# A change to a kernel

A Trainium2 kernel in raw Bass. Each change is traced through the code before it is run; then its result is given, and at the end why.

## The inputs

From the reference program:

~~~python
D_MODEL = 1024
BATCH = 1
SEQ = 1024
DEPTH = 2
N_META = 16
BLOCK = 128
PAD = BLOCK - N_META
WINDOW = 128
ROPE_THETA = 10000.0
HEAD_DIM = 64
A_HEADS = 4
A_KV_HEADS = 2
A_WIDTH = A_HEADS * HEAD_DIM
B_HEADS = 4
B_QK_DIM = HEAD_DIM
B_V_DIM = 2 * HEAD_DIM
B_WIDTH = B_HEADS * B_V_DIM
C_HEADS = 4
C_DK = HEAD_DIM
C_DV = HEAD_DIM
C_WIDTH = C_HEADS * C_DV
C_CHUNK = 16
D_MIX = A_WIDTH + B_WIDTH + C_WIDTH
IN_SPLITS = (A_WIDTH, A_KV_HEADS * HEAD_DIM, A_KV_HEADS * HEAD_DIM, A_WIDTH,
             2 * B_HEADS * B_QK_DIM, 2 * B_HEADS * B_QK_DIM, B_WIDTH, B_WIDTH,
             C_HEADS * C_DK, C_WIDTH, C_HEADS * C_DK, C_HEADS * C_DK, C_WIDTH)
N_IN = sum(IN_SPLITS)
ALPHA = (2 * DEPTH) ** 0.25
BETA = (8 * DEPTH) ** -0.25
LN_EPS = 1e-5
RMS_EPS = 1e-6
NEG = -1e30
F_MIN = 1e-30
kernel_name = "hymba_style_bidir_hybrid_block"
_drawn_inputs = setup_inputs
def setup_inputs(seed: int = 0) -> dict:
    key = jax.random.key(seed)
    ks = jax.random.split(key, 14)
    nrm = jax.random.normal
    return {
        "x": nrm(ks[0], (BATCH, SEQ, D_MODEL), jnp.float32),
        "meta": nrm(ks[1], (N_META, D_MODEL), jnp.float32),
        "emb_ln_g": 1.0 + 0.02 * nrm(ks[2], (D_MODEL,), jnp.float32),
        "emb_ln_b": 0.02 * nrm(ks[3], (D_MODEL,), jnp.float32),
        "w_in": nrm(ks[4], (DEPTH, D_MODEL, N_IN), jnp.float32) * D_MODEL ** -0.5,
        "w_out": nrm(ks[5], (DEPTH, D_MIX, D_MODEL), jnp.float32) * (D_MIX ** -0.5) * BETA,
        "a_sink": 0.5 * nrm(ks[6], (DEPTH, A_HEADS), jnp.float32),
        "b_lam": 0.1 * nrm(ks[7], (DEPTH, 4, B_QK_DIM), jnp.float32),
        "b_subln_w": 1.0 + 0.02 * nrm(ks[8], (DEPTH, B_WIDTH), jnp.float32),
        "c_lb_logits": 0.5 * nrm(ks[9], (DEPTH, C_HEADS * C_DK), jnp.float32),
        "c_norm_w": 1.0 + 0.02 * nrm(ks[10], (DEPTH, C_WIDTH), jnp.float32),
        "ln_g": 1.0 + 0.02 * nrm(ks[11], (DEPTH, D_MODEL), jnp.float32),
        "ln_b": 0.02 * nrm(ks[12], (DEPTH, D_MODEL), jnp.float32),
    }
def setup_inputs(seed=0):
    import zlib
    import numpy as np
    out = dict(_drawn_inputs(seed))
    spreads = {}
    factors = {'meta': 3.306,
     'a_sink': 64.0,
     'b_subln_w': 23.769,
     'c_lb_logits': 6.551,
     'c_norm_w': 25.026}
    for name, (base, spread) in spreads.items():
        noise = np.random.default_rng([zlib.crc32(name.encode()), seed]).standard_normal(out[name].shape)
        drawn = base * np.exp(spread * noise) if base else spread * noise
        out[name] = __import__('jax').numpy.asarray(drawn.astype(out[name].dtype))
    for name, factor in factors.items():
        out[name] = (out[name] * factor).astype(out[name].dtype)
    return out
~~~

## The kernel

This version passes the check below. Parts that the changes do not touch are left out, as marked.

~~~python
from contextlib import ExitStack
import numpy as np
import concourse.bass as bass
from concourse import mybir
ALU = mybir.AluOpType
ACT = mybir.ActivationFunctionType
F32 = mybir.dt.float32
F32R = mybir.dt.float32r
I32 = mybir.dt.int32
AX = mybir.AxisListType
P = 128
DM = 1024
DEPTH = 2
META = 16
HD = 64
REAL = 8
TILES = REAL + 1
MT = REAL
TOK = REAL * P + META
KT = DM // P
CW = 256
W_LOADS = 2
W_PIECES = 4
PIECE = KT // W_PIECES
# ... lines 25 to 31 left out
LEVELS = 8
HALF = [0] + [2 ** (i - 1) for i in range(1, LEVELS)]
H_ROWS = P // 2
def span(h):
    return TOK if h <= META // 2 else REAL * P
SEG_N = [TOK if h <= META else REAL * P for h in (1, 2, 4, 8, 16, 32, 64, 128)]
SEG_LEN = [n // h for n, h in zip(SEG_N, (1, 2, 4, 8, 16, 32, 64, 128))]
SEG_AT = [sum(SEG_LEN[:i]) for i in range(8)]
SEG_ALL = sum(SEG_LEN)
GROUPS = ["C0", "C1", "A", "B0", "B1", "B2", "B3"]
B_HEADS = ["B0", "B1", "B2", "B3"]
Y_COL = {"A": 0, "B0": 256, "B1": 384, "B2": 512, "B3": 640, "C0": 768, "C1": 896}
Y_WIDTH = {g: 256 if g == "A" else 128 for g in GROUPS}
Y_SLOTS = 4
# ... lines 46 to 51 stand in the diff
    return TILES if l < DEPTH - 1 else REAL
def cols(t):
    return slice(t * P, t * P + rows(t))
def numbered(keys):
    return {k: i + 1 for i, k in enumerate(keys)}
def chunk_list():
    def c_qf(p):
        return [(QC + P * p, P), (ZF + P * p, P)]
# ... lines 60 to 62 left out
    for p in range(2):
# ... lines 64 to 66 left out
        out.append((g, "vg", [(IC + P * p, P), (GC + P * p, P)]))
        if p == 0:
            out += [("B0", "vg", b_vg(0)), ("C1", "qf", c_qf(1)), ("C1", "b", [(ZB + P, P)])]
        else:
            out += [("B1", "vg", b_vg(1)), ("B2", "vg", b_vg(2))]
    out += [("A", "kv", [(KA, CW)]), ("B3", "vg", b_vg(3)), ("A", "q", [(QA, CW)]), ("A", "g", [(GA, CW)])]
# ... lines 73 to 80 left out
BESIDE = {("B2", "qk"): "B0", ("B3", "qk"): "B1", ("O", 0): "B2", ("O", 1): "B3"}
def loads_before(i):
    return sum(len(CHUNKS[j][3]) for j in range(i % 2, i + 1, 2))
def t_order(g):
    if g == "C0":
# ... lines 86 to 88 left out
def units(l, g, name):
    if g[0] == "C" and name != "vg":
# ... lines 91 to 93 left out
    if g == "O" or (g == "A" and name in ("q", "g")):
        return list(range(q_tiles(l)))
    return list(range(TILES))
def fills(g):
    t = [("C1", n, (f, j)) for n, f, j in t_order("C1")]
    def vg(h, a, b):
        return [(h, "vg", x) for x in range(a, b)]
    if g == "C0":
        out = {"pre": vg("C0", 0, 3), ("u", 2): [t[0]], ("u", 4): [t[1]], ("u", 6): [t[2]], "st": [t[3]]}
        out.update({("lev", i): [u] for i, u in enumerate(vg("C0", 3, 9) + vg("B0", 0, 9))})
        out.update({("o", i): [u] for i, u in zip((0, 1, 3, 4, 6), t[4:])})
    else:
# ... lines 106 to 112 stand in the diff
    + [("o", t) for t in range(TILES)]
def filled_at(g, place):
    return FILL[g].get(place, [])
def start_of(l):
    u = [("C0", n, (f, j)) for n, f, j in t_order("C0")]
    if l == 0:
        h = [("h", t) for t in range(TILES)]
        return h[0:3] + [u[0], h[3], u[1], h[4], h[5], u[2], h[6], u[3], h[7], u[4], h[8]] + u[5:]
    h = [("h", t) for t in range(TILES - H_LAG + 1, TILES)]
    return [u[0], h[0], u[1], h[1], u[2], h[2]] + u[3:]
START_AFTER = [[] for _ in range(TILES + 1)]
for _u in start_of(0):
    _at = {("h", 0): 2, ("h", 1): 3, ("h", 2): 4, ("h", 3): 5, ("h", 4): 6, ("h", 5): 7, ("h", 6): 8,
           ("C0", "qf", (0, 0)): 5, ("C0", "qf", (1, 0)): 6, ("C0", "qf", (0, 1)): 7}.get(_u, TILES)
    START_AFTER[_at].append(_u)
# ... lines 128 to 133 stand in the diff
    return max(t - 1, 0), min(t + 1, REAL - 1) - max(t - 1, 0) + 1
def level_keys(lev):
    return ["level", "level_meta"] if HALF[lev] <= META // 2 else ["level"]
def b_passes(l):
    return list(zip([*B_HEADS], [*B_HEADS[1:], None]))
def after_next(nx):
    return B_HEADS[B_HEADS.index(nx) + 1] if nx and nx != B_HEADS[-1] else None
def early(g):
    return [(0, 0), (1, 0)] if g != "B0" else []
def b_steps(l, nx):
    n = q_tiles(l)
    parts, turned, rounded = ([[] for _ in range(n)] for _ in range(3))
    if nx:
        halves = [(nx, u, half) for u in units(l, nx, "qk") if u not in early(nx) for half in range(2)]
        q, r = divmod(len(halves), n - 3)
        ends = [(t + 1) * q + min(t + 1, r) for t in range(n)]
        parts = [halves[a:b] for a, b in zip([0] + ends, ends)]
# ... lines 151 to 164 left out
def b_step(l, g, t, k):
    steps = [(h, u) for h in B_HEADS for u in range(q_tiles(l))]
    i = steps.index((g, t)) + k
    return steps[i] if 0 <= i < len(steps) else None
def bank_plan():
# ... lines 170 to 178 left out
    for l in range(DEPTH):
# ... lines 180 to 189 left out
        for g in ("C0", "C1"):
# ... lines 191 to 261 left out
HT = [("h", 0, TILES)] + [x for l in range(DEPTH) for x in
                          [("y", l, q_tiles(l))] + ([("h", l + 1, TILES)] if l < DEPTH - 1 else [])]
T_SPLIT = numbered([(w, l, t, j) for w, l, n in HT for t in range(n) for j in range(2)])
NORM = numbered([("I", t) for t in range(TILES)] + [(l, t) for l in range(DEPTH) for t in range(q_tiles(l))])
HEADS_IN = [(l, g, x, t) for l in range(DEPTH) for g, x in [("A", "kv"), ("A", "q")] + [(h, "qk") for h in B_HEADS]
            for t in (range(len(T_PIECES)) if x == "qk" else units(l, g, x))]
QK_PIECE = numbered([x for x in HEADS_IN if x[2] == "qk"])
ROPE = numbered(HEADS_IN)
QK_HI = numbered(HEADS_IN)
Y_OUT = numbered([(l, g, t) for l in range(DEPTH) for g in GROUPS for t in range(q_tiles(l))])
LEVEL = numbered([(l, g, lev) for l in range(DEPTH) for g in ("C0", "C1") for lev in range(1, LEVELS)])
SEG = numbered([(l, g, lev) for l in range(DEPTH) for g in ("C0", "C1") for lev in range(LEVELS + 1)])
C_PAIR = numbered([(l, g) for l in range(DEPTH) for g in ("C0", "C1")])
RSTD = numbered([("I", t) for t in range(TILES)] + [x for l in range(DEPTH) for x in
                [(l, g, t) for g in GROUPS if g != "A" for t in range(q_tiles(l))]
                + [(l, t) for t in range(q_tiles(l))]])
A_HEAD = numbered([(l, t, h) for l in range(DEPTH) for t in range(q_tiles(l)) for h in range(4)])
A_PV = numbered([(l, t, h) for l in range(DEPTH) for t in range(q_tiles(l)) for h in range(3)])
A_KV = numbered([(l, t) for l in range(DEPTH) for t in range(TILES)])
B_COMP = numbered([(l, g, t, c) for l in range(DEPTH) for g in B_HEADS for t in range(q_tiles(l)) for c in range(2)])
B_STEP = numbered([(l, g, t) for l in range(DEPTH) for g in B_HEADS for t in range(q_tiles(l))])
B_HEAD = numbered([(l, g) for l in range(DEPTH) for g in B_HEADS])
def gate_units(l):
    out = [x for x in start_of(l) if x[0] != "h"]
    out += [x for g in ("C0", "C1") for place in PLACES for x in filled_at(g, place)]
    out += [x for x in fills_of_a() if x[0] == "B3"]
    return out + [("A", "g", t) for t in range(q_tiles(l))]
GATE = numbered([(l, *x) for l in range(DEPTH) for x in gate_units(l)])
VG = numbered([k for k in GATE if k[2] == "vg"])
VG_AT = {n: k for k, n in VG.items()}
def shape_constants():
    pos = np.zeros((P, TILES), np.float32)
    for t in range(REAL):
        pos[:, t] = META + t * P + np.arange(P)
    pos[:META, MT] = np.arange(META)
# ... lines 297 to 305 left out
    near = np.stack([pair[p, :LEVELS - 1, p // H_ROWS * H_ROWS:(p // H_ROWS + 1) * H_ROWS] for p in range(P)])
# ... lines 307 to 310 left out
    of_meta = np.where(j < META, 0, NEG).astype(np.float32) + zero
    meta_q = np.where(j <= P - META + i, 0, NEG).astype(np.float32)
    band = np.concatenate([of_meta, prev, zero, nxt, of_meta, zero, nxt, of_meta, meta_q], axis=1)
    rope_t = np.zeros((P, 2, TOK), np.float32)
    for i, tab in enumerate((cos, sin)):
        by_token = tab.transpose(1, 0, 2).reshape(TILES * P, HD // 2)[:TOK]
        rope_t[:, i, :] = np.tile(by_token.T, (P // (HD // 2), 1))
    return {"eye": np.eye(P, dtype=np.float32), "rope_cos": np.concatenate([cos, cos], axis=2),
            "rope_sin": np.concatenate([-sin, sin], axis=2), "pair_mask": near, "band_mask": band,
# ... lines 320 to 322 left out
def band_columns(t):
    if t == MT:
        return slice(896, 1152)
    if t == 0:
        return slice(512, 896)
    return slice(0, 384) if t == REAL - 1 else slice(0, 512)
def build(nc, x, meta, emb_ln_g, emb_ln_b, w_in, w_out, a_sink, b_lam, c_lb_logits, norm_cols,
          ln_g, ln_b, eye, rope_cos, rope_sin, pair_mask, band_mask, rope_t, out):
    top = ExitStack()
    def sb(stack, name, shape, dt=F32):
        return stack.enter_context(nc.sbuf_tensor(name, shape, dt))
    def sem(name):
        return top.enter_context(nc.semaphore(name))
    h_dram = nc.dram_tensor("h_dram", (TILES, P, DM), F32, kind="Internal").ap()
    y_dram = nc.dram_tensor("y_dram", (TILES, P, DM), F32, kind="Internal").ap()
    hT_hi = sb(top, "hT_hi", [P, KT * TOK + P - META], F32R)
    hT_lo = sb(top, "hT_lo", [P, KT * TOK + P - META], F32R)
# ... lines 340 to 347 left out
    pair_sb = sb(top, "pair_sb", [P, LEVELS - 1, H_ROWS])
    band_sb = sb(top, "band_sb", [P, BAND_W])
    norm_w = sb(top, "norm_w", [P, DEPTH, 6])
    y_stage = sb(top, "y_stage", [P, Y_SLOTS, 256])
# ... lines 352 to 362 left out
    rstd = sb(top, "rstd", [P, TILES, 2])
    sumsq = sb(top, "sumsq", [P, TILES, 2])
# ... lines 365 to 373 left out
    eps_rms = sb(top, "eps_rms", [P, 1])
# ... lines 375 to 380 left out
    ln_w = sb(so, "ln_w", [P, 2, DM])
    lam_sb = sb(so, "lam_sb", [P, DEPTH, 4, HD])
    lam_tmp = sb(so, "lam_tmp", [P, HD])
    stats = sb(so, "stats", [P, TILES, 2, 6])
    so.close()
    sc = ExitStack()
    KF_, QB_, QF_, KB_ = range(4)
# ... lines 388 to 394 stand in the diff
    q_c = sb(sc, "q_c", [P, TOK])
    k_sel = sb(sc, "k_sel", [P, TOK + H_ROWS - META])
    seg = sb(sc, "seg", [P, 2, SEG_ALL])
    sc.close()
    sa = ExitStack()
    nat_a = sb(sa, "nat_a", [P, 2, 256])
    ra = sb(sa, "ra", [P, 2, 256])
# ... lines 402 to 406 left out
    k_a = sb(sa, "k_a", [P, 4, TOK], F32R)
# ... lines 408 to 412 left out
    p1_b = sb(sB, "p1_b", [P, TOK])
# ... lines 414 to 416 left out
    meta_s = sb(sB, "meta_s", [P, 2, 2, TILES, META])
    meta_k = sb(sB, "meta_k", [P, 2, 2 * META], F32R)
    sm = ExitStack()
    meta_rows = sb(sm, "meta_rows", [P, 2, 4 * TOK])
    sm.close()
    qk_b = sb(sB, "qk_b", [P, 2, 4, TOK], F32R)
    rot = sb(sB, "rot", [P, 3, T_MAX])
    qk_t = sb(sB, "qk_t", [P, 2, T_MAX])
    rope_sb = sb(sB, "rope_sb", [P, 2, TOK])
    sB.close()
    y_load = qk_b[:, 1].bitcast(F32).rearrange("p s t -> p (s t)")[:, 0:2 * DM].rearrange("p (s c) -> p s c", s=2)
    psum = top.enter_context(nc.psum_tensor("psum", [P, 8, 512], F32))
    filled = [sem(f"bank{b}_filled") for b in range(8)]
    released = [sem(f"bank{b}_released") for b in range(8)]
# ... lines 431 to 444 left out
    rstd_ready = sem("rstd_ready")
    scaled = sem("scaled")
    h_ready = sem("h_ready")
    half_ready = sem("half_ready")
    hi_split = sem("hi_split")
    w_scaled = sem("w_scaled")
    gate_den = sem("gate_den")
    gate_sig = sem("gate_sig")
    gate_ready = sem("gate_ready")
    seg_ready = sem("seg_ready")
    level_selected = sem("level_selected")
    scores_c_ready = sem("scores_c_ready")
    state_ready = sem("state_ready")
    roped = sem("roped")
    qk_hi = sem("qk_hi")
    qk_lo_done = sem("qk_lo_done")
    qk_placed = sem("qk_placed")
    rope_in = sem("rope_in")
    a_kv_out = sem("a_kv_out")
    a_masked = sem("a_masked")
    a_exp = sem("a_exp")
    a_sinks = sem("a_sinks")
    a_pv = sem("a_pv")
# ... lines 468 to 478 left out
    def view(t, p0, np_, off, dims):
        full = t[:]
        width = full.ap[0][0]
        return bass.AP(tensor=full.tensor, offset=p0 * width + off, ap=[[width, np_], *dims])
    def every_second(t, first, off, n):
        full = t[:]
        width = full.ap[0][0]
        return bass.AP(tensor=full.tensor, offset=first * width + off, ap=[[2 * width, P // 2], [1, n]])
    def h_rows(h, j, t):
        return h[:, 0:KT * TOK].rearrange("p (k c) -> p k c", k=KT)[:, 4 * j:4 * j + 4, cols(t)]
# ... lines 489 to 492 left out
    def meta_rows_of(g):
        return meta_rows[0:2 * META, 1 - slot_of(g), 0:REAL * P]
    def bank(key):
        return BANK[key][0]
    def wait_free(eng, key):
        b, n = BANK[key]
        if n:
            eng.wait_ge(released[b], n)
    def wait_filled(eng, key):
        b, n = BANK[key]
        eng.wait_ge(filled[b], n + 1)
    def wait_read(eng, key):
        b, n = BANK[key]
        eng.wait_ge(released[b], n + 1)
# ... lines 507 to 511 left out
    def group_end(eng, l, g):
        wait_y(eng, l, g, q_tiles(l) - 1)
# ... lines 514 to 531 left out
    def _(sp):
# ... lines 533 to 535 left out
        def load_chunk(l, g, name):
# ... lines 537 to 541 left out
            for j in range(W_LOADS):
                ks = slice(j * KT // W_LOADS, (j + 1) * KT // W_LOADS)
                at = 0
                for c0, n in CHUNKS[i][3]:
                    sp.dma_start(w_raw[:, i % 2, ks, at:at + n], w[:, ks, c0:c0 + n]).then_inc(w_loaded[i % 2][j], 16)
# ... lines 547 to 563 left out
        def save_y(l, g, t):
# ... lines 565 to 567 left out
            sp.dma_start(y_dram[t, 0:rows(t), c:c + Y_WIDTH[g]],
                         y_stage[0:rows(t), n % Y_SLOTS, 0:Y_WIDTH[g]]).then_inc(y_saved[n % Y_SLOTS], 16)
        def place_qk(l, g, j, halves=range(2)):
# ... lines 571 to 597 left out
        sp.dma_start(hbuf[0:META, MT], meta).then_inc(rows_in[MT], 16)
# ... lines 599 to 666 left out
    def _(pool):
# ... lines 668 to 674 left out
        def split_chunk(l, g, name, head=None):
            i = CHUNK[l, g, name]
            n = sum(p[1] for p in CHUNKS[i][3])
            for j in range(W_PIECES):
                ks = slice(j * PIECE, (j + 1) * PIECE)
# ... lines 680 to 683 left out
                if g == "O" and j:
                    pool.wait_ge(norm_w_in, 16)
                    pool.tensor_tensor(raw, raw, view(norm_w, 0, P, l * 6 + (j - 1) * PIECE, [[1, PIECE], [0, n]]),
                                       ALU.mult).then_inc(w_scaled, 1)
# ... lines 688 to 717 left out
    def _(pe):
# ... lines 719 to 726 left out
        def project(l, g, name, x, half=None):
# ... lines 728 to 738 left out
            ks = range(KT) if half is None else range(half * KT // 2, (half + 1) * KT // 2)
# ... lines 740 to 750 left out
            if half != 0:
                last.then_inc(filled[b], 1)
# ... lines 753 to 755 left out
        def transpose_y(l, t):
            pe.wait_ge(y_in[t % 2], 16 * (sum((q_tiles(m) + 1 - t % 2) // 2 for m in range(l)) + t // 2 + 1))
            transpose_rows("y", l, t, y_load[:, t % 2])
        def transpose_rows(what, l, t, src):
            for j in range(2):
# ... lines 761 to 767 left out
                last.then_inc(filled[b], 1)
        def mix_c(l, g):
            def fill(place):
                for u in filled_at(g, place):
                    project(l, *u)
            fill("pre")
            def level_product(lev, hh, p0, out_at, k_at, n):
                rs = slice(hh * HD, (hh + 1) * HD)
                h = HALF[lev]
                o_ap = psum[p0:p0 + H_ROWS, out_at[0] + hh, out_at[1]:out_at[1] + n]
                if lev == 0:
                    q_ap = q_c[rs, k_at:k_at + n]
                elif h == H_ROWS:
                    q_ap = qk[rs, QB_, k_at - h:k_at] if p0 else qk[rs, QF_, k_at + h:k_at + 2 * h]
                else:
                    q_ap = level_ap(lev, "q", hh * HD, HD, k_at, n)
                    o_ap = o_ap.rearrange("p (n s h) -> p n s h", s=2, h=h)
                return nc.tensor.matmul(o_ap, k_sel[rs, k_at:k_at + H_ROWS], q_ap, start=True, stop=True)
            for lev in range(LEVELS):
# ... lines 787 to 791 left out
                for t in range(REAL):
                    for p0 in (0, H_ROWS):
                        for hh in range(2):
                            last = level_product(lev, hh, p0, (bank(key), t * H_ROWS), t * P + p0, H_ROWS)
                last.then_inc(filled[bank(key)], 1)
                if "level_meta" in level_keys(lev):
                    key = ("level_meta", l, g, lev)
                    wait_free(pe, key)
                    for hh in range(2):
                        last = level_product(lev, hh, 0, (bank(key), 0), MT * P, META)
                    last.then_inc(filled[bank(key)], 1)
                fill(("lev", 2 * lev))
                fill(("lev", 2 * lev + 1))
            pe.wait_ge(seg_ready, SEG[l, g, LEVELS])
            def k_transposes(t):
                key = ("knat", l, g, t)
                wait_free(pe, key)
                for d in range(2):
                    last = nc.tensor.transpose(psum[0:rows(t), bank(key), d * P:(d + 1) * P],
                                               qk[:, k_slot(d), cols(t)], ident[:])
                last.then_inc(filled[bank(key)], 1)
            order = [MT, *range(REAL)]
            k_transposes(order[0])
            for i, t in enumerate(order):
                if i + 1 < TILES:
                    k_transposes(order[i + 1])
                fill(("u", i))
                key = ("u", l, g, t)
                wait_free(pe, key)
                wait_read(pe, ("knat", l, g, t))
                wait_read(pe, ("unit", l, g, "vg", t))
                for d in range(2):
                    last = nc.tensor.matmul(psum[:, bank(key), d * P:(d + 1) * P], k_nat[0:rows(t), i % 2, d, :],
                                            vg_c[0:rows(t), t, 0:P], start=True, stop=True)
                last.then_inc(filled[bank(key)], 1)
# ... lines 827 to 851 stand in the diff
            pe.wait_ge(roped, ROPE[l, g, x, t])
            wait_free(pe, key)
            for j in range(2):
                last = nc.tensor.transpose(psum[:, b, j * P:(j + 1) * P], src(j), ident[:])
            last.then_inc(filled[b], 1)
        def row_product(out_of, q_of, k_of):
            for i, (a, b) in enumerate(((0, 0), (1, 0), (0, 1))):
                last = [nc.tensor.matmul(out_of(r), q_of(a, r), k_of(b, r), start=i == 0, stop=i == 2)
                        for r in range(2)]
            return last
        def mix_a(l):
            g = "A"
            n_q = q_tiles(l)
# ... lines 865 to 868 left out
            def scores(t, p):
# ... lines 870 to 877 left out
                for at, ks in ((0, cols(MT)), (P, slice(f * P, (f + n) * P))):
                    w = ks.stop - ks.start
                    last = row_product(
                        lambda r: psum[0:m, bank(keys[r]), at:at + w],
                        lambda i, r: q_a[r * HD:(r + 1) * HD, t % 2, 2 * i + p, 0:m],
                        lambda i, r: k_a[r * HD:(r + 1) * HD, 2 * i + p, ks])
                for key, ins in zip(keys, last):
                    ins.then_inc(filled[bank(key)], 1)
            def p_transposes(t, h):
# ... lines 887 to 894 left out
                last.then_inc(filled[b], 1)
            def values(t, h):
# ... lines 897 to 903 left out
                for j in range(n + 1):
                    last = nc.tensor.matmul(psum[0:m, bank(o_key), h * HD:(h + 1) * HD], pT_a[:, h % 2, j, 0:m],
                                            v_a[:, f + j - 1 if j else MT, v0:v0 + HD], start=j == 0, stop=j == n)
                last.then_inc(a_pv if h < 3 else filled[bank(o_key)], 1)
# ... lines 908 to 945 left out
        def meta_scores(l, g):
            pe.wait_ge(b_keys, 4 * B_HEAD[l, g])
            for i in range(2):
# ... lines 949 to 953 left out
                last.then_inc(filled[bank(key)], 1)
        def meta_turned(l, g):
# ... lines 956 to 966 left out
            last.then_inc(filled[bank(key)], 1)
        def pass_b(l, g, nx):
            def scores(step):
# ... lines 970 to 984 left out
                for key, ins in zip(keys, last):
                    ins.then_inc(filled[bank(key)], 1)
            def transposes(t, j):
# ... lines 988 to 995 left out
                last.then_inc(filled[b], 1)
            def values(t, ks=range(TILES)):
# ... lines 998 to 1000 left out
                if ks[0] == 0:
                    if t == 0:
                        wait_read(pe, ("unit", l, g, "vg", TILES - 1))
# ... lines 1004 to 1009 left out
                if ks[-1] == TILES - 1:
                    last.then_inc(filled[b], 1)
# ... lines 1012 to 1072 left out
    def _(act):
        n_sca = [0]
        def then(ins):
            n_sca[0] += 1
            ins.then_inc(sca, 1)
            act.wait_ge(sca, n_sca[0])
# ... lines 1079 to 1084 left out
        def rstd_of(l, t):
# ... lines 1086 to 1091 left out
            nc.scalar.activation(hbuf[0:m, t, :], hbuf[0:m, t, :], ACT.Identity, scale=rstd[0:m, t, 0:1],
                                 bias=rstd[0:m, t, 1:2]).then_inc(rstd_ready, 1)
        def gate_in(u):
# ... lines 1095 to 1097 left out
            if name == "vg":
# ... lines 1099 to 1102 left out
                nc.scalar.activation(ge_of(u), psum[:, b, P:2 * P], ACT.Exp, scale=-1.0).then_inc(released[b], 1)
            elif g == "A":
# ... lines 1105 to 1108 left out
                nc.scalar.activation(ge_a[:, x % 2, :], psum[:, b, 0:256], ACT.Exp, scale=-1.0)\
                    .then_inc(released[b], 1)
            else:
# ... lines 1112 to 1119 left out
                nc.scalar.activation(dst, src, ACT.Exp, scale=-1.0).then_inc(released[b], 1)
        def sigmoid(u):
# ... lines 1122 to 1131 left out
            then(nc.scalar.activation(dst, src, ACT.Ln, bias=one_c[0:dst.shape[0]]))
            nc.scalar.activation(dst, dst, ACT.Exp, scale=-1.0).then_inc(gate_sig, 1)
# ... lines 1134 to 1142 left out
        def mix_c(l, g):
            def fill(place):
                for u in filled_at(g, place):
                    if u == ("B0", "vg", 0):
                        act.wait_ge(h_saved, 16 * TILES * (l + 1))
                    gate_step((l, *u))
            fill("pre")
            for lev in range(LEVELS):
                if lev:
# ... lines 1152 to 1156 left out
                    fill(("lev", 2 * lev - 2))
                    fill(("lev", 2 * lev - 1))
            fill(("lev", 2 * LEVELS - 2))
            fill(("lev", 2 * LEVELS - 1))
            def k_rows(i, t):
                key = ("knat", l, g, t)
                wait_filled(act, key)
                if i >= 2:
                    wait_filled(act, ("u", l, g, [MT, *range(REAL)][i - 2]))
                m = rows(t)
                nc.scalar.copy(k_nat[0:m, i % 2], psum[0:m, bank(key), 0:2 * P].rearrange("p (d c) -> p d c", d=2))\
                    .then_inc(released[bank(key)], 1)
            order = [MT, *range(REAL)]
            k_rows(0, order[0])
            for i, t in enumerate(order):
                if i + 1 < TILES:
                    k_rows(i + 1, order[i + 1])
                fill(("u", i))
                key = ("u", l, g, t)
                wait_filled(act, key)
                src = psum[:, bank(key), 0:2 * P].rearrange("p (d c) -> p d c", d=2)
                for p0 in (0, HD):
# ... lines 1179 to 1195 stand in the diff
            nc.scalar.copy(dst, psum[:, bank(key), 0:2 * P].rearrange("p (s c) -> p s c", s=2)[:, :, 0:rows(t)])\
                .then_inc(qk_hi, 1)
        def group_a(l):
            g = "A"
            n_q = q_tiles(l)
            def kv_hi(t):
                head_hi(("kT", l, g, t), l, g, "kv", k_a[:, 0:2, cols(t)])
            def q_hi(t):
                head_hi(("qT", l, g, t), l, g, "q", q_a[:, t % 2, 0:2, 0:rows(t)])
            def exps(t, h):
# ... lines 1206 to 1210 left out
                nc.scalar.activation(s_a[0:m, i, h, 0:w], s_a[0:m, i, h, 0:w], ACT.Exp, scale=SCALE,
                                     bias=neg_max[0:m, i, h:h + 1], accum_out=row_sum[0:m, i, h:h + 1])\
                    .then_inc(a_exp, 1)
                nc.scalar.activation(sink_exp[0:m, i, h:h + 1], sink_sb[0:m, l, h:h + 1], ACT.Exp,
                                     bias=neg_max[0:m, i, h:h + 1]).then_inc(a_sinks, 1)
            def evac_probs(t, h):
# ... lines 1217 to 1226 left out
                nc.scalar.copy(pT_a[:, h % 2, 0:n + 1, 0:m], src[:, 0:n + 1, 0:m]).then_inc(released[bank(key)], 1)
# ... lines 1228 to 1234 left out
            for u in fills_of_a():
                if u[0] == "B3":
                    gate_step((l, *u))
                if u == ("B3", "vg", 5):
# ... lines 1239 to 1267 left out
        def meta_rows_out(l, g):
            for i in range(2):
                key = ("metaT", l, g, i)
                wait_filled(act, key)
                nc.scalar.copy(meta_rows_of(g)[:, i * 512:(i + 1) * 512], psum[0:2 * META, bank(key), :])\
                    .then_inc(released[bank(key)], 1)
        def meta_out(l, g):
# ... lines 1275 to 1279 left out
            nc.scalar.copy(meta_s[:, slot_of(g), :, 0:REAL, :], src[:, :, 0:REAL, :]).then_inc(released[bank(key)], 1)
        def pass_b(l, g, nx):
            def exps(step, c):
# ... lines 1283 to 1288 left out
                nc.scalar.activation(probs[:, REAL * P:TOK], meta_s[0:m, slot_of(g), c, t, :], ACT.Exp, scale=SCALE,
                                     bias=neg_max[0:m, i, c:c + 1], accum_out=row_sum[0:m, i, 2 * c + 1:2 * c + 2])
                nc.scalar.activation(probs[:, 0:REAL * P].rearrange("p (i n) -> p i n", i=2), psum[0:m, b:b + 2, :],
                                     ACT.Exp, scale=SCALE, bias=neg_max[0:m, i, c:c + 1],
                                     accum_out=row_sum[0:m, i, 2 * c:2 * c + 1]).then_inc(released[b], 1)
            def evac_probs(t, j):
# ... lines 1295 to 1299 left out
                nc.scalar.copy(aT_b[:, 3 * j:3 * j + 3, 0:m],
                               psum[:, b, 0:3 * P].rearrange("p (k c) -> p k c", k=3)[:, :, 0:m])\
                    .then_inc(released[b], 1)
            def values_out(t):
# ... lines 1304 to 1308 left out
                nc.scalar.copy(o_b[0:rows(t), n % 2, :], psum[0:rows(t), b, 0:P]).then_inc(released[b], 1)
            def norm(step):
# ... lines 1311 to 1314 left out
                then(nc.scalar.activation(b_junk[0:m, :], o_b[0:m, n % 2, :], ACT.Square,
                                          accum_out=sumsq[0:m, t, 0:1]))
                then(nc.scalar.activation(rstd[0:m, t, 0:1], sumsq[0:m, t, 0:1], ACT.Ln, bias=eps_rms[0:m],
                                          scale=fscale[0:m, n % 4, :]))
                nc.scalar.activation(rstd[0:m, t, 0:1], rstd[0:m, t, 0:1], ACT.Exp, scale=-0.5).then_inc(rstd_ready, 1)
# ... lines 1320 to 1348 left out
        nc.scalar.activation(lbl[:], lbl[:], ACT.Exp).then_inc(setup_s, 1)
# ... lines 1350 to 1394 left out
    def _(dve):
        n_vec = [0]
        def then(ins):
            n_vec[0] += 1
            ins.then_inc(vec, 1)
            dve.wait_ge(vec, n_vec[0])
        tt, ts, stt = nc.vector.tensor_tensor, nc.vector.tensor_scalar, nc.vector.scalar_tensor_tensor
        def release(key):
            dve.sem_inc(released[bank(key)], 1)
        def lo_of_rows(what, l, t):
            for j in range(2):
                key = (what, l, t, j)
                dve.wait_ge(hi_split, T_SPLIT[key])
                tt(h_rows(hT_lo, j, t),
                   psum[:, bank(key), :].rearrange("p (k c) -> p k c", k=4)[:, :, 0:rows(t)],
                   h_rows(hT_hi, j, t).bitcast(F32), ALU.subtract).then_inc(released[bank(key)], 1)
        def ln_stats(l, t, halves=(0, 1)):
# ... lines 1412 to 1417 left out
        def ln_apply(l, t):
            m = rows(t)
            dve.wait_ge(rstd_ready, RSTD[l, t])
            if l == DEPTH - 1 and t == REAL - 1:
                a, b = (slice(i * 512, (i + 1) * 512) for i in range(2))
                tt(hbuf[0:m, t, a], hbuf[0:m, t, a], ln_w[0:m, 0, a], ALU.mult).then_inc(scaled, 1)
# ... lines 1424 to 1427 left out
            tt(row, row, ln_w[0:m, 0, :], ALU.mult).then_inc(scaled, 1)
        def gate_bound(u):
# ... lines 1430 to 1435 left out
            ts(e, e, G_MAX, None, ALU.min).then_inc(gate_den, 1)
        def gate_out(u):
            l, g, name, x = u
            dve.wait_ge(gate_sig, GATE[u])
            if name == "vg":
                z = vg_of(u)[:, P:2 * P]
                ins = tt(z, z, ge_of(u), ALU.mult)
            elif g == "A":
                z = g_a[:, x % 2, :]
                ins = tt(z, z, ge_of(u), ALU.mult)
            else:
                p = int(g[1])
                d, s = piece_of(u)
                if d is None:
                    ins = tt(q_c[:, s], q_c[:, s], seg[:, 1, s], ALU.mult)
                else:
                    k, f = qk[:, k_slot(d), s], seg[:, d, s]
                    then(stt(k, k, one_lb[:, l, p:p + 1], f, ALU.mult, ALU.mult))
                    ins = ts(f, f, one_lb[:, l, p:p + 1], lb[:, l, p:p + 1], ALU.mult, ALU.add)
            ins.then_inc(gate_ready, 1)
# ... lines 1456 to 1464 left out
        for h in (hT_hi, hT_lo):
            nc.vector.memset(h[:, KT * TOK:].bitcast(F32), 0.0)
        nc.vector.memset(eps_ln[:], LN_EPS)
        nc.vector.memset(eps_rms[:], RMS_EPS)
        nc.vector.memset(one_c[:], 1.0)
        dve.wait_ge(setup_in, 16 * (1 + 2 * DEPTH))
        for l in range(DEPTH):
            for i in range(2):
                then(nc.vector.tensor_tensor_reduce(lam_tmp[:], lam_sb[:, l, 2 * i, :], lam_sb[:, l, 2 * i + 1, :],
                                                    1.0, 0.0, ALU.mult, ALU.add, lam_dot[:, l, i:i + 1]))
# ... lines 1475 to 1479 left out
        for l in range(DEPTH):
            then(stt(neg_lam[:, l:l + 1], lam_exp[:, l, 1:2], -LAM_INIT[l], lam_exp[:, l, 0:1], ALU.add, ALU.subtract))
        then(tt(lb_sum[:], lbl[:, 0], lbl[:, 1], ALU.add))
        then(nc.vector.reciprocal(lb_sum[:], lb_sum[:]))
        for l in range(DEPTH):
            then(tt(lbl[:, l], lbl[:, l], lb_sum[:], ALU.mult))
# ... lines 1486 to 1488 left out
        then(ts(one_lb[:], lb[:], -1.0, 1.0, ALU.mult, ALU.add))
        def y_slot(l, g, t):
            n = Y_OUT[l, g, t]
            s = n % Y_SLOTS
            before = (n - 1) // Y_SLOTS if s else n // Y_SLOTS - 1
            if before > 0:
                dve.wait_ge(y_saved[s], 16 * before)
            return s
        def group_c(l, g):
            def fill(place):
                for u in filled_at(g, place):
# ... lines 1500 to 1505 stand in the diff
            then(tt(qk[:, QB_, :], q_c[:], seg[:, 1, 0:TOK], ALU.mult))
            dve.sem_inc(seg_ready, 1)
            fill("pre")
            near, far = slice(0, H_ROWS), slice(H_ROWS, P)
            for lev in range(LEVELS):
                if lev:
                    fill(("lev", 2 * lev - 2))
                    fill(("lev", 2 * lev - 1))
                    wait_filled(dve, (level_keys(lev)[-1], l, g, lev))
                    extend_segments(lev)
                    dve.sem_inc(seg_ready, 1)
                key = ("level", l, g, lev)
                b = bank(key)
# ... lines 1519 to 1527 stand in the diff
                        scores))
                release(key)
                if "level_meta" in level_keys(lev):
# ... lines 1531 to 1537 stand in the diff
            fill(("lev", 2 * LEVELS - 2))
            fill(("lev", 2 * LEVELS - 1))
            for i in range(TILES):
                fill(("u", i))
            wait_read(dve, ("u", l, g, REAL - 1))
            fwd = [MT, *range(REAL)]
            bwd = [*range(REAL - 1, -1, -1), MT]
            for i in range(TILES - 1):
                for d, order in ((0, fwd), (1, bwd)):
                    a, b_ = order[i], order[i + 1]
                    if i == 0:
                        ins = nc.vector.tensor_copy(state[:, d, b_], uu[:, a, d, :])
                    else:
                        tot = seg[:, d, SEG_AT[7] + a:SEG_AT[7] + a + 1]
                        ins = stt(state[:, d, b_], state[:, d, a], tot, uu[:, a, d, :], ALU.mult, ALU.add)
                then(ins)
# ... lines 1554 to 1570 stand in the diff
            at = SEG_AT[lev - 1]
            tot = [view(seg, 0, P, at + side, [[SEG_ALL, 2], [2, n], [0, h]]) for side in (0, 1)]
            left = view(qk, 0, P, KF_ * TOK, [[(QB_ - KF_) * TOK, 2], [2 * h, n], [1, h]])
            right = view(qk, 0, P, QF_ * TOK + h, [[(KB_ - QF_) * TOK, 2], [2 * h, n], [1, h]])
            tt(left, left, tot[1], ALU.mult)
            tt(right, right, tot[0], ALU.mult)
            then(tt(view(seg, 0, P, SEG_AT[lev], [[SEG_ALL, 2], [1, n]]),
                    view(seg, 0, P, at, [[SEG_ALL, 2], [2, n]]),
                    view(seg, 0, P, at + 1, [[SEG_ALL, 2], [2, n]]), ALU.mult))
        def rope(key, dst, n, tmp):
# ... lines 1581 to 1583 left out
            cs = view(cos_sb, 0, P, t * HD, [[0, n], [1, HD]])
# ... lines 1585 to 1589 left out
            tt(view(tmp, 0, P, 0, [[HD, n], [1, HD]]), src.rearrange("p (n c) -> p n c", n=n), cs, ALU.mult)
            for to, frm in ((0, HD // 2), (HD // 2, 0)):
                ins = tt(view(tmp, 0, P, 256 + to, [[HD, n], [1, HD // 2]]),
                         view(psum, 0, P, base + frm, [[HD, n], [1, HD // 2]]),
                         view(sin_sb, 0, P, t * HD + to, [[0, n], [1, HD // 2]]), ALU.mult)
            ins.then_inc(released[bank(key)], 1)
            wait_read(dve, key)
            return lambda: tt(dst, tmp_half(tmp, 0, n, dst), tmp_half(tmp, 256, n, dst), ALU.add).then_inc(roped, 1)
        def tmp_half(tmp, off, n, dst):
            if len(dst.shape) == 4:
                return view(tmp, 0, P, off, [[HD, n], [0, 2], [1, HD]])
            return view(tmp, 0, P, off, [[1, n * HD]])
        def head_lo(key, l, g, x, hi, lo):
# ... lines 1603 to 1605 left out
            tt(lo, psum[:, b, 0:2 * P].rearrange("p (s c) -> p s c", s=2)[:, :, 0:rows(t)], hi.bitcast(F32),
               ALU.subtract).then_inc(released[b], 1)
        def group_a(l):
            g = "A"
            n_q = q_tiles(l)
# ... lines 1611 to 1615 left out
            def kv_lo(t):
                head_lo(("kT", l, g, t), l, g, "kv", k_a[:, 0:2, cols(t)], k_a[:, 2:4, cols(t)])
# ... lines 1618 to 1625 left out
            def mask(t, h):
# ... lines 1627 to 1640 left out
                ts(neg_max[0:m, i, h:h + 1], neg_max[0:m, i, h:h + 1], -1.0, None, ALU.mult).then_inc(a_masked, 1)
# ... lines 1642 to 1648 left out
            for b in range(2, 6):
                ins = nc.vector.memset(psum[:, b, META:P], 0.0)
# ... lines 1651 to 1661 left out
            for t in range(n_q):
# ... lines 1663 to 1680 left out
                for h in range(4):
                    hs = slice(h * HD, (h + 1) * HD)
                    ins = stt(y_stage[0:m, s, hs], psum[0:m, bank(key), hs], inv_sum[0:m, i, h:h + 1], g_a[0:m, i, hs],
                              ALU.mult, ALU.mult)
                ins.then_inc(released[bank(key)], 1)
        def qk_rope(l, g, u):
# ... lines 1687 to 1692 left out
            if f == 0:
# ... lines 1694 to 1696 left out
                tt(rot[:, 1, 0:n], src, sin, ALU.mult).then_inc(released[bank(key)], 1)
# ... lines 1698 to 1710 left out
        def meta_keys(l, g):
# ... lines 1712 to 1714 left out
            for part in range(2):
                for c in range(2):
                    rs = slice(c * HD, (c + 1) * HD)
                    nc.vector.tensor_copy(meta_k[rs, part, c * META:(c + 1) * META],
                                          qk_b[rs, slot_of(g), 2 * part + 1, cols(MT)]).then_inc(b_keys, 1)
# ... lines 1720 to 1731 left out
        def pass_b(l, g, nx):
            def maximum(step, c):
# ... lines 1734 to 1740 left out
                stt(neg_max[0:m, i, c:c + 1], row_max[0:m, i, c:c + 1], -SCALE, meta_max[0:m, slot_of(g), c, t:t + 1],
                    ALU.mult, ALU.min).then_inc(b_max, 1)
            def combine(step):
# ... lines 1744 to 1752 left out
                stt(p0_b[0:m, i, 0:TOK], p1_b[0:m, :], coef[0:m, j, 0:1], p0_b[0:m, i, 0:TOK],
                    ALU.mult, ALU.add).then_inc(b_comb, 1)
                stt(fscale[0:m, j, :], inv_sum[0:m, j, 0:1], 1.0 / P, inv_sum[0:m, j, 0:1],
                    ALU.mult, ALU.mult).then_inc(b_scale, 1)
            def finish(step):
# ... lines 1758 to 1762 left out
                dve.wait_ge(rstd_ready, RSTD[l, g, t])
# ... lines 1764 to 1766 left out
                stt(y_stage[0:m, s, 0:P], o_b[0:m, n % 2, :], coef[0:m, j, 1:2], vg_b[0:m, head_no(g), t, P:2 * P],
                    ALU.mult, ALU.mult).then_inc(b_y, 1)
# ... lines 1769 to 1797 left out
        for l in range(DEPTH):
# ... lines 1799 to 1827 left out
            dve.wait_ge(a_exp, A_HEAD[l, q_tiles(l) - 1, 3])
# ... lines 1829 to 1892 left out
~~~

## The check

Each version is built for the chip and then run in the instruction-level simulator with its race detector on. The run must end, and the outputs must be finite and agree with the reference within bounds. A version can fail by a data race, a semaphore race, a deadlock, NaN or inf, wrong values, a read of memory that it has not written, or a refusal by the build. The simulator fills memory that was never written with NaN and refuses most reads of bytes that still belong to an earlier tile. The race detector takes semaphore waits and drains, with what follows from them, as order. Queue order serves between TensorE's matmuls and transposes, except in the row-tile case below; on another engine it does not order a compute instruction's write after an earlier compute instruction's read, whatever the distance. It also counts as data races, when nothing orders them, two engines on one PSUM bank and 32-partition quadrant, reads included; two matmuls from different row tiles of one tiling mode into one bank and quadrant; and two Pool instructions in which different Q7 cores both read or both write the same 16 partitions, the cores being counted from each operand's start partition. A wait on an engine's compute instruction covers its earlier compute instructions. Most reads of SBUF or PSUM bytes last written under another tensor's name are refused, padding included.

## Change 1, to the kernel above

~~~diff
--- before.py
+++ after.py
@@ -46,6 +46,7 @@
 Y_LAG = 3
 H_LAG = 4
 GE_SLOTS = 3
+C_ROUND = 3
 def rows(t):
     return META if t == MT else P
 def q_tiles(l):
@@ -106,7 +107,7 @@
         out = {"pre": vg("C1", 0, 2), "st": vg("B2", 3, 5)}
         out.update({("lev", i): [u] for i, u in enumerate(vg("C1", 2, 9) + vg("B1", 0, 9))})
         out.update({("u", i): [u] for i, u in zip((2, 4, 6), vg("B2", 0, 3))})
-        out.update({("o", i): [u] for i, u in zip((0, 2, 4, 6), vg("B2", 5, 9))})
+        out.update({("o", i): [u] for i, u in zip((0, 1, 3, 4), vg("B2", 5, 9))})
     return out
 FILL = {g: fills(g) for g in ("C0", "C1")}
 PLACES = ["pre"] + [("lev", i) for i in range(2 * LEVELS)] + [("u", i) for i in range(TILES)] + ["st"] \
@@ -128,6 +129,9 @@
 def fills_of_a():
     b3 = [("B3", "vg", x) for x in range(TILES)]
     return b3[0:5] + [("A", "q", 0)] + b3[5:7] + [("A", "q", 1)] + b3[7:9]
+def rounds_c(l):
+    n = q_tiles(l)
+    return [range(t, min(t + C_ROUND, n)) for t in range(0, n, C_ROUND)]
 def window(t):
     if t == MT:
         return 0, 1
@@ -388,7 +392,7 @@
     pc = sb(sc, "pc", [P, REAL, 2, P])
     uu = sb(sc, "uu", [P, TILES, 2, HD])
     state = sb(sc, "state", [P, 2, TILES, HD])
-    pc_meta = sb(sc, "pc_meta", [META, 2, META])
+    pc_meta = sb(sc, "pc_meta", [H_ROWS, 2, H_ROWS])
     k_nat = sb(sc, "k_nat", [P, 2, 2, P])
     vg_c = sb(sc, "vg_c", [P, TILES, 2 * P])
     qk = sb(sc, "qk", [P, 4, TOK])
@@ -827,25 +831,39 @@
             fill("st")
             pe.wait_ge(state_ready, C_PAIR[l, g])
             pe.wait_ge(scores_c_ready, C_PAIR[l, g])
-            for t in range(q_tiles(l)):
-                key = ("o", l, g, t)
-                b, m = bank(key), rows(t)
-                wait_free(pe, key)
+            halves = (slice(0, H_ROWS), slice(H_ROWS, P))
+            def state_products(t):
+                b = bank(("o", l, g, t))
+                wait_free(pe, ("o", l, g, t))
                 first = True
                 for d, slot in enumerate((QF_, QB_)):
                     if t == (MT, REAL - 1)[d]:
                         continue
-                    for hh in range(2):
-                        hs = slice(hh * HD, (hh + 1) * HD)
-                        nc.tensor.matmul(psum[0:m, b + hh, 0:HD], qk[hs, slot, cols(t)], state[hs, d, t, :],
-                                         start=first, stop=False)
+                    for th in range(1 if t == MT else 2):
+                        at = t * P + th * H_ROWS
+                        for hh in range(2):
+                            q_ap = view(qk, hh * HD, HD, slot * TOK + at, [[1, H_ROWS]])
+                            nc.tensor.matmul(psum[halves[th], b + hh, 0:HD], q_ap, state[halves[hh], d, t, :],
+                                             start=first, stop=False)
                     first = False
-                for hh in range(2):
-                    s_ap = pc_meta[:, hh, :] if t == MT else pc[:, t, hh, :]
-                    last = nc.tensor.matmul(psum[0:m, b + hh, 0:HD], s_ap, vg_c[0:m, t, hh * HD:(hh + 1) * HD],
-                                            start=False, stop=True)
-                last.then_inc(filled[b], 1)
-                fill(("o", t))
+            def score_products(t, flip):
+                b = bank(("o", l, g, t))
+                for th in range(1 if t == MT else 2):
+                    for kh in range(1 if t == MT else 2):
+                        hh, ks = kh ^ flip, halves[kh]
+                        s_ap = pc_meta[:, hh, :] if t == MT else pc[ks, t, hh, halves[th ^ kh]]
+                        last = nc.tensor.matmul(psum[halves[th], b + hh, 0:HD], s_ap, vg_c[ks, t, hh * HD:(hh + 1) * HD],
+                                                start=False, stop=t == MT or flip == 1)
+                return last
+            for ts in rounds_c(l):
+                for t in ts:
+                    state_products(t)
+                for t in ts:
+                    score_products(t, 0)
+                for t in ts:
+                    score_products(t, 1).then_inc(filled[bank(("o", l, g, t))], 1)
+                for t in ts:
+                    fill(("o", t))
         def transposes_of(key, x, src):
             l, g, t = key[1:]
             b = bank(key)
@@ -1179,17 +1197,20 @@
                     ins = nc.scalar.copy(uu[p0:p0 + HD, t], src[p0:p0 + HD, :, p0:p0 + HD])
                 ins.then_inc(released[bank(key)], 1)
             fill("st")
-            for t in range(q_tiles(l)):
-                key = ("o", l, g, t)
-                wait_filled(act, key)
-                m = rows(t)
-                for hh in range(2):
-                    then(nc.scalar.activation(k_nat[0:m, 0, 0, hh * HD:(hh + 1) * HD],
-                                              psum[0:m, bank(key) + hh, 0:HD], ACT.Square,
-                                              accum_out=sumsq[0:m, t, hh:hh + 1]))
-                then(nc.scalar.activation(rstd[0:m, t, :], sumsq[0:m, t, :], ACT.Ln, bias=eps_rms[0:m], scale=1.0 / HD))
-                nc.scalar.activation(rstd[0:m, t, :], rstd[0:m, t, :], ACT.Exp, scale=-0.5).then_inc(rstd_ready, 1)
-                fill(("o", t))
+            for ts in rounds_c(l):
+                for t in ts:
+                    key = ("o", l, g, t)
+                    wait_filled(act, key)
+                    m = rows(t)
+                    for hh in range(2):
+                        then(nc.scalar.activation(k_nat[0:m, 0, 0, hh * HD:(hh + 1) * HD],
+                                                  psum[0:m, bank(key) + hh, 0:HD], ACT.Square,
+                                                  accum_out=sumsq[0:m, t, hh:hh + 1]))
+                    then(nc.scalar.activation(rstd[0:m, t, :], sumsq[0:m, t, :], ACT.Ln, bias=eps_rms[0:m],
+                                              scale=1.0 / HD))
+                    nc.scalar.activation(rstd[0:m, t, :], rstd[0:m, t, :], ACT.Exp, scale=-0.5).then_inc(rstd_ready, 1)
+                for t in ts:
+                    fill(("o", t))
         def head_hi(key, l, g, x, dst):
             t = key[3]
             wait_filled(act, key)
@@ -1500,6 +1521,7 @@
                     gate_step((l, *u))
             dve.wait_ge(gate_ready, GATE[(l, g, *[(n, (f, j)) for n, f, j in t_order(g)][-1])])
             nc.vector.memset(k_sel[:, TOK:], 0.0)
+            then(nc.vector.memset(pc_meta[:], 0.0))
             then(tt(k_sel[:, 0:TOK], qk[:, KF_, :], qk[:, KB_, :], ALU.add))
             dve.sem_inc(seg_ready, 1)
             then(tt(qk[:, QF_, :], q_c[:], seg[:, 0, 0:TOK], ALU.mult))
@@ -1519,9 +1541,7 @@
                 wait_filled(dve, key)
                 scores = psum[:, b:b + 2, :].rearrange("p h (n t) -> p n h t", n=REAL)
                 if HALF[lev] == H_ROWS:
-                    then(nc.vector.tensor_copy(pc[far, :, :, far], pc[far, :, :, near]))
-                    nc.vector.tensor_copy(pc[near, :, :, far], scores[near])
-                    then(nc.vector.tensor_copy(pc[far, :, :, near], scores[far]))
+                    then(nc.vector.tensor_copy(pc[:, :, :, far], scores))
                 else:
                     then(nc.vector.copy_predicated(
                         pc[:, :, :, near], view(pair_sb, 0, P, lev * H_ROWS, [[0, REAL], [0, 2], [1, H_ROWS]]).bitcast(I32),
@@ -1531,7 +1551,7 @@
                     key = ("level_meta", l, g, lev)
                     wait_filled(dve, key)
                     then(nc.vector.copy_predicated(
-                        pc_meta[:], view(pair_sb, 0, META, lev * H_ROWS, [[0, 2], [1, META]]).bitcast(I32),
+                        pc_meta[0:META, :, 0:META], view(pair_sb, 0, META, lev * H_ROWS, [[0, 2], [1, META]]).bitcast(I32),
                         psum[0:META, bank(key):bank(key) + 2, 0:META]))
                     release(key)
             dve.sem_inc(scores_c_ready, 1)
@@ -1554,17 +1574,19 @@
             dve.sem_inc(state_ready, 1)
             fill("st")
             dve.wait_ge(gate_ready, GATE[l, g, "vg", TILES - 1])
-            for t in range(q_tiles(l)):
-                key = ("o", l, g, t)
-                m = rows(t)
-                dve.wait_ge(rstd_ready, RSTD[l, g, t])
-                s = y_slot(l, g, t)
-                for hh in range(2):
-                    hs = slice(hh * HD, (hh + 1) * HD)
-                    ins = stt(y_stage[0:m, s, hs], psum[0:m, bank(key) + hh, 0:HD], rstd[0:m, t, hh:hh + 1],
-                              vg_c[0:m, t, P + hh * HD:P + (hh + 1) * HD], ALU.mult, ALU.mult)
-                ins.then_inc(released[bank(key)], 1)
-                fill(("o", t))
+            for ts in rounds_c(l):
+                for t in ts:
+                    key = ("o", l, g, t)
+                    m = rows(t)
+                    dve.wait_ge(rstd_ready, RSTD[l, g, t])
+                    s = y_slot(l, g, t)
+                    for hh in range(2):
+                        hs = slice(hh * HD, (hh + 1) * HD)
+                        ins = stt(y_stage[0:m, s, hs], psum[0:m, bank(key) + hh, 0:HD], rstd[0:m, t, hh:hh + 1],
+                                  vg_c[0:m, t, P + hh * HD:P + (hh + 1) * HD], ALU.mult, ALU.mult)
+                    ins.then_inc(released[bank(key)], 1)
+                for t in ts:
+                    fill(("o", t))
         def extend_segments(lev):
             h = HALF[lev]
             n = span(h) // (2 * h)
~~~

### Trace

1. The diff, hunk by hunk.
   - `C_ROUND = 3` is added.
   - The C1 fills at `("o", i)` move from places 0, 2, 4, 6 to 0, 1, 3, 4.
   - `rounds_c(l)` cuts the query tiles into ranges of three.
   - `pc_meta` grows from `[META, 2, META]` to `[H_ROWS, 2, H_ROWS]`.
   - PE: the products of "o" become `state_products`, `score_products(t, 0)` and `score_products(t, 1)`, run by rounds. They write banks `b` and `b + 1` of each `o` key.
   - ACT: the squares and rstd are walked by rounds, with the fills after each round.
   - DVE: a memset of `pc_meta` is added, the level 7 copies shrink to one, the `pc_meta` operand is sliced, and the output loop goes by rounds.

2. Round counts. In layer 0, n = 9 gives [0,1,2], [3,4,5], [6,7,8]. In layer 1, n = 8 gives [0,1,2], [3,4,5], [6,7]. All three engines use the same function. Fill places 0, 1, 3, 4 and 6 exist in both layers. The order of the units does not change, so `GATE` and `VG` number them as before. RSTD and Y_OUT keep tile order.

3. Do three `o` keys fit at once? Each takes two banks, so a round holds six. PE runs `wait_free` for all three before it fills any. If the plan gave only two pairs of banks, this would deadlock. The `bank_plan` lines are left out, so the question stays open. The unchanged `BANK` counts hold only if fills and `o` keys use different banks, which is also unseen.

4. Layout of `pc`. `level_product` writes rows `p0:p0+64`. For levels 0 to 6 the queries come from the keys' own half. These land in `pc[..., near]`, and the seven masks are meant to cover the 64 by 64 block. At level 7, p0 = 0 uses `QF_` at k_at+64 and p0 = 64 uses `QB_` at k_at-64, both the opposite half. `pc[:, :, :, far] = scores` has shape [128, 8, 2, 64] on both sides. The reader takes `halves[th ^ kh]`: equal halves give near, different halves give far. The values agree, and `then` plus `scores_c_ready` orders the copy before PE.

5. Is `pc_meta` written where it is read? PE reads `pc_meta[:, hh, :]`, 64 by 64. The new memset fills all 64 rows and columns, `then` waits for it, and levels 0 to 4 fill the 16 by 16 corner. The matching operand `vg_c[0:64, MT]` includes rows 16 to 63. The gate code reads whole-partition `psum[:, b, P:2 * P]`, and hT has a zeroed tail of P - META columns for such full-width reads. The value copy itself is in left-out lines, but those rows appear finite and are multiplied by zero.

6. Can the memset in C1 overtake PE's read of `pc_meta` in C0? In layer 0, DVE has waited for `RSTD[l, "C0", 8]`. That follows ACT's `wait_filled` on tile 8, which follows PE's last product there. The memset is ordered. Layer 1 never reads `pc_meta` in "o".

7. The state operand for MT. Only d = 1 runs, with slot `QB_` = 1, so elements 1040+1024 to 1040+1087 are read. The last 48 are tokens 0 to 47 of `QF_`, already written and within the tensor. They produce output rows 16 to 63, which ACT and DVE skip with `0:m`.

8. Accumulation flags. For t = 0 at d = 0, `start=True` is issued once for each (th, hh), each a separate bank and pair of quadrants. Afterwards `start=False`. t = 7 has only d = 0 and MT only d = 1, and each gets its start. For the full tiles, scores then add kh = 0 and kh = 1 for each bank and half; MT has only kh = 0. The sums are complete.

9. Which row tile writes which bank? State: `state[halves[hh]]` has contraction rows 64·hh and writes bank b+hh, so row tile 0 goes to b and row tile 64 to b+1. `score_products(t, 0)`: hh = kh, the same pairing. `score_products(t, 1)`: hh = kh ^ 1.
   - kh = 0 reads rows 0:64 and writes b+1.
   - kh = 1 reads rows 64:128 and writes b.

   So at t = 0, th = 0, bank b, partitions 0:64, row tile 0 writes in state and in flip 0, and row tile 64 writes in flip 1. All are 64-row by 64-column tiles, thus one tiling mode.

10. Does anything order those two? Between flip 0 of t = 0 and flip 1 of t = 0, PE issues the flip 0 products of tiles 1 and 2, eight matmuls. No `wait_ge`, no semaphore increment and no drain stands there; the only increment is on the flip 1 result. `wait_free` occurs in `state_products`, before both. The round provides distance only. The Trainium skill's PSUM page says different row tiles may not access one bank at once and leaves synchronisation to software, with `PSUM_COLLISION` measured. Its TensorE page says matmuls complete in program order yet overlap across tiles, which makes a real collision at this distance doubtful. The check, however, does not accept queue order across row tiles.

11. Did the earlier version have this conflict? Its state products used 64 rows, paired hh to bank b+hh, and the score product used all 128 rows, a different tiling mode, with one row position. The crossing pairing is new. MT has it as well: the state product hh = 1 from row tile 64 writes b+1, then flip 1 with kh = 0 writes b+1 from row tile 0.

12. Consumers. `filled` rides on the last flip 1 matmul, and a wait on it covers the earlier ones, so ACT's squares and DVE's reads are ordered. `released` comes from DVE after its last read.

13. Space and shift. `pc_meta` grows from 128 to 512 bytes per partition. The total cannot be formed from the printed lines. The operands are fp32, in SBUF for the memset and PSUM to SBUF for the copy, all legal on VectorE.

14. Weighing. Values, initialisation and cross-engine waits hold. The fault met first is in the first round of C0 in layer 0: bank b, quadrants 0 and 1, written from row tiles 0 and 64 with nothing but queue order and distance between. It is present in every schedule. The hidden bank plan is only a possible deadlock. The forecast is a data race; a pass would need the detector to treat intervening matmuls as order.

Verdict before the run: it fails with a data race (chance of passing: 27 in 100).

### Result

The version failed with a data race.

~~~text
PsumBankConflict: PSUM bank conflict (core 0): PE WRITE(psum) and the earlier PE WRITE(psum) both use PSUM bank 7, partitions 0-31, and nothing orders them: the earlier instruction is PE instruction #1144 and engine PE is only synchronized with PE instructions through #1094. PSUM collision: two Tensor Engine matmuls from different row tiles (stationary operands at SBUF partitions 64 and 0, tiling mode 64x64) write the same PSUM bank quadrant (partitions 0-63 and 0-63) without ordering. The PE array runs different row tiles of one tiling mode concurrently; on trn2 this is NRT error 1004 (PSUM_COLLISION) at 4 or more fp32 columns per matmul and silently wrong sums at 1-2 columns.
Prior Instruction I-3119 :  PE Matmult out=[dt.float32@psum_set+3584:[[4096, 64], [1, 64]]] in=[dt.float32@vg_c_set+147520:[[2304, 64], [1, 64]], dt.float32@pc_set+131264:[[2048, 64], [1, 64]]] start_tensor_calc=False stop_tensor_calc=False tile_size=(64, 64) tile_position=(64, 0) 
Current Instruction I-3130 :  PE Matmult out=[dt.float32@psum_set+3584:[[4096, 64], [1, 64]]] in=[dt.float32@vg_c_set+64:[[2304, 64], [1, 64]], dt.float32@pc_set+128:[[2048, 64], [1, 64]]] start_tensor_calc=False stop_tensor_calc=True tile_size=(64, 64) tile_position=(0, 0) 
~~~

## Trying a fix

Steps 9 and 10 found it: at tile 0, bank 7 is `b + 1`. The flip 0 write #1144 (I-3119, row tile 64) and the flip 1 write I-3130 (row tile 0) share it; PE is synchronized through #1094 only. A PE wait on flip 0's completion is needed.

~~~diff
--- before.py
+++ after.py
@@ -277,4 +277,5 @@
 SEG = numbered([(l, g, lev) for l in range(DEPTH) for g in ("C0", "C1") for lev in range(LEVELS + 1)])
 C_PAIR = numbered([(l, g) for l in range(DEPTH) for g in ("C0", "C1")])
+C_FLIP = numbered([(l, g, t) for l in range(DEPTH) for g in ("C0", "C1") for t in range(q_tiles(l))])
 RSTD = numbered([("I", t) for t in range(TILES)] + [x for l in range(DEPTH) for x in
                 [(l, g, t) for g in GROUPS if g != "A" for t in range(q_tiles(l))]
@@ -460,4 +461,5 @@
     scores_c_ready = sem("scores_c_ready")
     state_ready = sem("state_ready")
+    c_flip = sem("c_flip")
     roped = sem("roped")
     qk_hi = sem("qk_hi")
@@ -860,6 +862,7 @@
                     state_products(t)
                 for t in ts:
-                    score_products(t, 0)
+                    score_products(t, 0).then_inc(c_flip, 1)
                 for t in ts:
+                    pe.wait_ge(c_flip, C_FLIP[l, g, t])
                     score_products(t, 1).then_inc(filled[bank(("o", l, g, t))], 1)
                 for t in ts:
~~~

The last flip 0 product of each tile increments `c_flip`, and the wait also covers that tile's state products, MT's included. Increments from later tiles follow the counted ones, so they are safe, and `C_FLIP` follows issue order through both layers and groups. One more semaphore is needed. The remaining risks are faults that this one hid: rows 16 to 63 of `vg_c` at MT, later rounds against the unseen bank plan, and the moved fills. Chance of passing: 82 in 100.

The patched version passed the check.

The run confirms that one completion wait for each tile orders flip 1 after flip 0 and the state products; the patched version was not run on a chip. It is a cure: the conflicting writes themselves are now ordered. It rules out any overlap of a tile's flip 1 with its own flip 0, and keeps the rounds, the crossed pairing and the 64-row meta operands. The printed code shows no second place to mend.

## Why change 1 failed

The deciding rule, that queue order does not serve across row tiles of one tiling mode in one bank and quadrant, comes from the check's statement; the Trainium skill's PSUM page also leaves this synchronisation to software. Before the change, the score products of the full tiles took all 128 rows, in another tiling mode than the 64-row state products. The skill measures error 1004 for overlapping row tiles; whether they overlap ten matmuls apart was not run, so harm on a chip is unclear.

The trace in hindsight. The forecast of the trace was right. Steps 9 and 10 decided it. Step 14's "bank b" as the place met first is false: flip 1 begins with th = 0, kh = 0, which gives hh = 1 and writes b+1. Step 11's "the score product used all 128 rows" is false for the meta tile, where `vg_c[0:m, t, ...]` has m = 16 rows. Step 10's eight matmuls of tiles 1 and 2 are right; the reported pair has ten between, with two left of tile 0. Step 3 rested on the left-out bank plan and step 5 on left-out value copies. The patched version keeps the rounds and the 64-row meta operands and passes, which settles both doubts for the simulator.

To carry over. When TensorE products are split into row tiles of one tiling mode and two of these row tiles write the same bank and quadrant, check that a completion wait, direct or through a chain of waits, or a drain orders the earlier writes before the first matmul from the other row tile; matmuls placed in between do not count as order for the check.
